# A change to a kernel

A Trainium2 kernel in raw Bass. Each change is traced through the code before it is run; then its result is given, and at the end why.

## The inputs

From the reference program:

~~~python
D_MODEL = 1024
BATCH = 1
SEQ = 256
DEPTH = 1
CHUNK = 64
RET_HEADS = 8
RET_QK_DIM = 64
RET_V_DIM = 128
DSA_HEADS = 8
DSA_HEAD_DIM = 64
DSA_KV_LATENT = 128
IDX_HEADS = 8
IDX_DIM = 64
IDX_TOPK = 256
Q_BLOCK = 128
N_BUCKETS = 32
MAX_DISTANCE = 128
N_GROUPS = 4
EXPERTS_PER_GROUP = 4
N_EXPERTS = N_GROUPS * EXPERTS_PER_GROUP
EXPERT_FF = 256
EXPERT_TOPK = 2
MOE_BLOCK = 4096
ROPE_BASE = 10000.0
NORM_EPS = 1e-6
GN_EPS = 1e-5
IN_SPLITS = (RET_HEADS * RET_QK_DIM, RET_HEADS * RET_QK_DIM, RET_HEADS * RET_V_DIM, RET_HEADS * RET_V_DIM,
             DSA_HEADS * DSA_HEAD_DIM, DSA_KV_LATENT, IDX_HEADS * IDX_DIM, IDX_DIM, IDX_HEADS)
D_IN = sum(IN_SPLITS)
MOBA_HEADS = 8
MOBA_HEAD_DIM = 64
MOBA_WIDTH = MOBA_HEADS * MOBA_HEAD_DIM
MOBA_BLOCK = 256
MOBA_TOPK = 3
MOBA_QCHUNK = 128
HGRN_HEADS = 4
HGRN_KDIM = 128
HGRN_VDIM = 128
HGRN_WIDTH = HGRN_HEADS * HGRN_VDIM
HGRN_CHUNK = 64
LOG_DECAY_MASK = -1e4
EXP_CLIP = 30.0
REL_BUCKETS = 32
REL_MAX_DIST = 2048
def setup_inputs(seed=0):
    out = dict(first_inputs(seed))
    for name, value in second_inputs(seed + 1).items():
        if name != "x":
            out[name + "_2"] = value
    return out
def setup_inputs(seed=0):
    import zlib
    import numpy as np
    out = dict(_drawn_inputs(seed))
    spreads = {}
    factors = {'b_ada': 6.07,
     'norm_mix_g': 3.943,
     'ret_gn_g': 7.783,
     'dsa_kv_norm_g': 8.0,
     'rel_bias': 3.607,
     'b_gate': 8.0,
     'norm_ffn_g': 3.242,
     'b_group_router': 8.0,
     'b_expert_router': 8.0,
     'q_norm_gain_2': 8.0,
     'k_norm_gain_2': 8.0,
     'hgrn_out_gain_2': 4.115,
     'rel_bias_2': 5.686}
    for name, (base, spread) in spreads.items():
        noise = np.random.default_rng([zlib.crc32(name.encode()), seed]).standard_normal(out[name].shape)
        drawn = base * np.exp(spread * noise) if base else spread * noise
        out[name] = jnp.asarray(drawn.astype(out[name].dtype))
    for name, factor in factors.items():
        out[name] = (out[name] * factor).astype(out[name].dtype)
    return out
~~~

## The kernel

This version passes the check below. Parts that the changes do not touch are left out, as marked.

~~~python
import math
from contextlib import ExitStack
import numpy as np
import concourse.bass as bass
from concourse import mybir
F32 = mybir.dt.float32
F32R = mybir.dt.float32r
U8 = mybir.dt.uint8
I32 = mybir.dt.int32
ALU = mybir.AluOpType
ACT = mybir.ActivationFunctionType
AX = mybir.AxisListType
# ... lines 13 to 15 left out
NEG = -1e30
# ... lines 17 to 23 stand in the diff
    def __call__(self, *key):
# ... lines 25 to 27 left out
    def at(self, *key):
        return self.sem, self.counts[key] if self.known else 1
# ... lines 30 to 34 left out
    def wait_ge(self, sem, n):
        if self.passed.get(id(sem), 0) < n:
            self.passed[id(sem)] = n
            self.eng.wait_ge(sem, n)
# ... lines 39 to 73 left out
AT = {p: i for i, p in enumerate(PIECES)}
# ... lines 75 to 108 left out
def tensors(nc, ctx):
# ... lines 110 to 112 left out
        at = -(-nc.sbuf_base // 32) * 32
        return sb(name, shape), nc.alloc_sbuf_tensor_at("s_" + name + "r", shape, F32R, offset=at)
    T = Names()
    PB = [ctx.enter_context(nc.psum_tensor(f"p_{i}", [128, 512], F32)) for i in range(8)]
    T.PZ, T.PT, T.PM = PB[0:4], PB[4:6], PB[6:8]
    T.raw, T.lo = sb2("raw", [128, NRAW, HC])
    T.hi = sb("hi", [128, NHL, HC], F32R)
    T.Ah, T.Al = sb("Ah", [128, 8, 256], F32R), sb("Al", [128, 8, 256], F32R)
    T.Bh, T.Bl = sb("Bh", [128, 8, 256], F32R), sb("Bl", [128, 8, 256], F32R)
    T.Ch, T.Cl = sb("Ch", [128, 4, 256], F32R), sb("Cl", [128, 4, 256], F32R)
    T.X = sb("X", [128, 2, 1024])
    T.ZC01, zc_r = sb2("ZC", [128, 2048])
    T.ZC = [T.ZC01[:, 1024 * j:1024 * j + 1024].rearrange("p (t d) -> p t d", t=2) for j in range(2)]
    T.GS, gs_r = sb2("GS", [128, 2, 2, 1024])
    T.RGS = sb("RGS", [128, 2, 1024])
    T.T12, t12_r = sb2("T12", [128, 2048])
    T.T1, T.T2 = (T.T12[:, 1024 * j:1024 * j + 1024].rearrange("p (k t) -> p k t", k=4) for j in range(2))
    T.BI = sb("BI", [128, 3072])
    T.L, l_r = sb2("L", [128, 2048])
    T.PP, pp_r = sb2("PP", [128, 2048])
    T.YR = sb("YR", [128, 2048])
    T.blob = sb("blob", [128, BLOB])
    T.masks = sb("masks", [128, 8, 128], U8)
    T.G1, T.G2 = sb("G1", [128, 1024]), sb("G2", [128, 1024])
    T.VC = sb("VC", [128, 80])
    T.CS = sb("CS", [128, 8, 32])
    T.SN = sb("SN", [128, 512])
    T.WR, T.RB = sb("WR", [128, 8, 20]), sb("RB", [128, 20])
    T.mc, T.mcols = sb("mc", [128, 2, 16]), sb("mcols", [128, 4, 8])
    T.ones, T.mhalf = sb("ones", [128, 128]), sb("mhalf", [128, 32])
    T.st = sb("st", [128, 512])
    T.SM = sb("SM", [128, 1536])
    T.KV, T.IK = (T.SM[:, 256 * j:256 * j + 256].rearrange("p (t d) -> p t d", t=2) for j in range(2))
    T.IW, T.DV = sb("IW", [128, 2, 8]), T.SM[:, 1280:1408].rearrange("p (t d) -> p t d", t=2)
    T.LT, T.IKT, T.DKT = T.SM[:, 512:768], T.SM[:, 768:1024], T.SM[:, 1024:1280]
    T.rl, T.gi = sb("rl", [128, 2, 20]), sb("gi", [1, 4], I32)
    T.hid, T.sg = sb("hid", [128, 2, 2, 256]), sb("sg", [128, 2, 256])
    sg = T.sg[:, :, :].rearrange("p t d -> p (t d)")
    T.VR, T.VRC, T.WKV = sg[:, 0:128], sg[0:8, 128:256], sg[:, 256:448]
    T.tab = sb("tab", [33, 16])
    T.ident = T.blob[:, EYE:EYE + 128]
    T.rope_c = T.blob[:, ROPE_C:ROPE_C + 128].rearrange("p (t d) -> p t d", t=2)
    T.rope_s = T.blob[:, ROPE_S:ROPE_S + 128].rearrange("p (t d) -> p t d", t=2)
    T.adm = T.blob[:, ADM:ADM + 512].rearrange("p (t s) -> p t s", t=2)
    T.rev4, T.rev16 = T.blob[:, REV:REV + 4], T.blob[:, REV + 4:REV + 20]
    T.oh = T.PP[0:33, 0:1022].rearrange("p (a j) -> p a j", a=2)
    T.wt = T.hid[0:8, :, :, :].rearrange("p a b c -> p (a b c)")[:, 0:1022].rearrange("p (a j) -> p a j", a=2)
    T.XR = T.YR[:, :].rearrange("p (t d) -> p t d", t=2)
    T.sns = [T.L[:, 512 * n:512 * n + 512] for n in range(4)]
    T.uF = T.L[:, :].rearrange("p (k t) -> p k t", k=8)
    T.uF2 = T.YR[:, :].rearrange("p (k t) -> p k t", k=8)
    T.g_mix, T.g_ffn, T.g_ret, T.g_in2 = T.VC[:, 8:16], T.VC[:, 16:24], T.VC[:, 24:32], T.VC[:, 32:40]
    T.g_hg, T.g_kvn, T.g_qn, T.g_kn = T.VC[:, 40:44], T.VC[:, 44:45], T.VC[:, 45:46], T.VC[:, 46:47]
    T.mb = T.VC[:, 47:79].rearrange("p (m c) -> p m c", m=4)
    T.sc = T.PP[:, 0:512].rearrange("p (t s) -> p t s", t=2)
    T.W = T.PP[:, 512:1536].rearrange("p (b t s) -> p b t s", b=2, t=2)
    T.RV = T.YR[:, :].rearrange("p (t d) -> p t d", t=2)
    T.YO = T.L[:, :].rearrange("p (t d) -> p t d", t=2)
    T.Dv = T.BI[:, :].rearrange("p (h t) -> p h t", h=8)
    T.M = T.GS[:, 1, :, :]
    T.junk = T.PP[:, :].rearrange("p (t d) -> p t d", t=2)
# ... lines 174 to 189 stand in the diff
    T.PL = [[T.SM[:, 0:512], T.SM[:, 512:1024]], [T.SN[:, :], T.SM[:, 1024:1536]]]
    T.fA, T.fS = T.L[:, 0:1024].rearrange("p (h t) -> p h t", h=4), T.L[:, 1024:2048].rearrange("p (h t) -> p h t", h=4)
    T.qks = [(T.PP[:, 0:512].rearrange("p (h t) -> p h t", h=4), T.PP[:, 1024:2048].rearrange("p (h t) -> p h t", h=4)),
             (T.GS[:, 0, 0, 0:512].rearrange("p (h t) -> p h t", h=4), T.GS[:, 0, 1, :].rearrange("p (h t) -> p h t", h=4))]
    T.SC = T.BI[:, 0:1536].rearrange("p (a h t) -> p a h t", a=3, h=4)
    T.sgw = T.hid[:, :, :, :].rearrange("p a b c -> p a (b c)")
    T.BV = T.YR[:, 0:1024].rearrange("p (t d) -> p t d", t=2)
    T.YB = T.YR[:, 1024:2048].rearrange("p (t d) -> p t d", t=2)
    T.agc = T.RGS[:, 1, :].rearrange("p (k t) -> p k t", k=4)
    T.AV = T.G1[:, :].rearrange("p (t d) -> p t d", t=2)
    T.scr = [nc.dram_tensor(f"scr{a}", [8, 511], F32, kind="Internal").ap() for a in range(2)]
    T.turn_bank = {}
    return T
def bias_view(T, tt):
    ns = 128 * (tt + 1)
    c0 = 0 if tt == 0 else 1024
    return T.BI[:, c0:c0 + 8 * ns].rearrange("p (h s) -> p h s", h=8)[:, :, ::-1]
def logit_view(T, tt):
# ... lines 208 to 227 stand in the diff
    gs = T.GS[:, :, :, :].rearrange("p w t d -> p (w t d)")
    slot = i % 4 if i < 8 else i % 2 if i < 20 else i - 16
    return [gs[:, 0:2048], gs[:, 2048:4096], T.T12[:, :], T.ZC01[:, :], T.RGS[:, :, :].rearrange("p t d -> p (t d)"),
            T.L[:, :], T.T12[:, :], T.BI[:, 1024:3072]][slot].rearrange("p (k n) -> p k n", k=4)
def signals(nc, ctx):
    S = Names()
    S.every = []
# ... lines 235 to 242 left out
    S.raw_in = [land(f"raw{j}") for j in range(NRAW)]
    S.ada_in = [land(f"ada{j}") for j in range(8)]
    S.c_in, S.eye_in, S.x_in, S.rows_in = land("c"), land("eye"), land("x"), land("rows")
    S.blob_in, S.onehot_in, S.tab_in, S.wkv_in, S.route_in = land("blob"), land("onehot"), land("tab"), land("wkv"), land("route")
    S.table_out, S.gain_in = land("table"), land("gain")
    S.bias_in = [[land(f"bias{a}{tt}") for tt in range(2)] for a in range(2)]
    S.decay_in, S.gate_bias_in = land("decay"), land("gatebias")
    S.p_in, S.masks_in, S.final_gain_in, S.out_done = land("p"), land("masks"), land("fg"), land("out")
    S.slots_in = land("slots")
    S.piece, S.turned, S.ada = of("pe_piece"), of("pe_turned"), of("pe_ada")
    S.pe_head, S.pe_tables, S.pe_dsa, S.pe_ret = of("pe_head"), of("pe_tables"), of("pe_dsa"), of("pe_ret")
    S.pe_route, S.pe_hgrn, S.pe_moba = of("pe_route"), of("pe_hgrn"), of("pe_moba")
    S.pe_gather, S.pe_rows = of("pe_gather"), of("pe_rows")
    S.hi, S.act_head, S.act_cols, S.act_ada = of("act_hi"), of("act_head"), of("act_cols"), of("act_ada")
    S.act_dsa, S.act_copy, S.act_ret, S.act_gate = of("act_dsa"), of("act_copy"), of("act_ret"), of("act_gate")
# ... lines 258 to 276 left out
def sp_program(sp, T, S, I, out):
# ... lines 278 to 286 left out
    def ada(i):
# ... lines 288 to 300 left out
        slot = i % 4 if i < 8 else i % 2 if i < 20 else i - 16
# ... lines 302 to 364 left out
def pool_program(pool, T, S, I):
# ... lines 366 to 401 left out
    def scale(tt):
        Lv = logit_view(T, tt)
        q.wait_ge(*S.dve_dsa.at("rc", tt))
# ... lines 405 to 408 left out
    pool.dma_start(T.BI[:, :], I["decay"]).then_inc(*S.decay_in(0))
    scale(1)
    q.wait_ge(*ada_used(S, 19))
    for w in range(2):
        for tt in range(2):
            pool.dma_start(T.GS[:, w, tt, :], I["b_gate"][:, 1024 * w:1024 * w + 1024].broadcast_to([128, 1024])).then_inc(*S.gate_bias_in(0))
# ... lines 415 to 421 left out
    pool.tensor_scalar(st[:, 8:10], st[:, 480:482], 1e-6, None, ALU.add).then_inc(*S.pool_res("first half"))
    q.wait_ge(*S.pool_res.at("first half"))
# ... lines 424 to 426 left out
    pool.tensor_tensor(st[:, 10:12], st[:, 8:10], T.mhalf[:, 0:2], ALU.pow).then_inc(*S.pool_res("rstd"))
# ... lines 428 to 434 stand in the diff
    rstd(S.pool_moe, ("r1",), 500, 496, 2, 1024.0, 1e-6)
# ... lines 436 to 444 left out
    for tt in range(2):
        per = 4 // (tt + 1)
        q.wait_ge(*S.dve_moba.at("rc", tt))
# ... lines 448 to 451 left out
def pe_program(pe, T, S):
    q = Seat(pe)
    PZ, PT, PM, ident = T.PZ, T.PT, T.PM, T.ident
    z_free = [[], [], [], []]
    t_free, m_free, turns = [None, None], [None, None], [0]
    def mm3(o, xh, xl, wh, wl, start, stop):
        pe.matmul(o, xh, wh, start=start, stop=False)
        pe.matmul(o, xh, wl, start=False, stop=False)
        return pe.matmul(o, xl, wh, start=False, stop=stop)
# ... lines 461 to 469 left out
    def piece(name, h, x, cols, hs, turned=False, banks=None):
        xh, xl = x
        banks = banks or PZ[2 * PAIR[name]:2 * PAIR[name] + 2]
        i = AT[name, h]
        wh, wl = wview(i, 2)
        q.wait_ge(*low_done(S, i))
        q.wait_ge(*S.dve_cols.at(*cols(h)))
        for tt in range(2):
            if h == 0:
                bank_ready(tt, banks)
            first, last = h == 0, h == hs - 1
            for c in range(2 * tt, 2 * tt + 2) if turned else ():
                o = banks[tt][:, 256 * (c % 2):256 * (c % 2) + 256]
                for j in range(2):
                    k = 2 * h + j
                    r = mm3(o, wh[:, j, 128 * c:128 * c + 128], wl[:, j, 128 * c:128 * c + 128], xh[:, k, :], xl[:, k, :],
                            first and j == 0 and c % 2 == 0, last and j == 1 and c % 2 == 1)
            for j in range(2) if not turned else ():
                k = 2 * h + j
                r = mm3(banks[tt][:, :], xh[:, k, tt * 128:tt * 128 + 128], xl[:, k, tt * 128:tt * 128 + 128], wh[:, j, :], wl[:, j, :],
                        first and j == 0, last and j == 1)
            r.then_inc(*S.piece(name, h, tt))
# ... lines 492 to 494 left out
    def turn_bank(*key):
        b = turns[0] % 2
        turns[0] += 1
        T.turn_bank[key] = b
        if t_free[b]:
            q.wait_ge(*t_free[b])
        return b
# ... lines 502 to 570 left out
    def dsa_out(tt):
        Pv = prob_view(T, tt)
        last = 2 * (tt + 1) - 1
# ... lines 574 to 864 left out
    router(1, range(4, 8)).then_inc(*S.pe_route("logits"))
    ple(1, 0, PZ[2])
    tri = T.rc[:, TRI:TRI + 128]
# ... lines 868 to 878 stand in the diff
    ada_spread(11)
    q.wait_ge(*m_free[0])
    ple(0, 1, PM[0])
    def gather(o, k, s0, n):
        for tt in range(2):
            for rows in (T.X2h, T.X2l):
                r = pe.matmul(o, rows[:, tt, 128 * k:128 * k + 128], T.P[:, tt, s0:s0 + n], start=tt == 0 and rows is T.X2h, stop=tt == 1 and rows is T.X2l)
        return r
    def gathered(k):
        return S.act_gather if k % 2 else S.dve_gather
    q.wait_ge(*S.dve_gather.at("rows", 1))
    q.wait_ge(*S.dve_route.at("P", 1))
    for z in range(4):
        if z in (0, 2):
# ... lines 893 to 904 stand in the diff
        q.wait_ge(*low_done(S, i))
        for b, s in enumerate(chunks_of(n)):
            for j in range(2):
# ... lines 908 to 917 stand in the diff
        for b in range(len(chunks_of(n))):
# ... lines 919 to 923 left out
    def down(n, h, cs, key):
        xh, xl = half(n)
# ... lines 926 to 934 stand in the diff
    def rows_back(s, c):
        q.wait_ge(*S.dve_rows.at("lo", s, c))
        q.wait_ge(*S.dve_route.at("back"))
# ... lines 938 to 946 stand in the diff
        q.wait_ge(*S.act_gather.at("hi", h))
        q.wait_ge(*S.dve_gather.at("lo", h))
        up_piece(0, h)
# ... lines 950 to 956 stand in the diff
            r.then_inc(*S.pe_route("gates"))
# ... lines 958 to 966 stand in the diff
        if n == 0:
            q.wait_ge(*gathered(2).at("big", 2))
            for tt in range(2):
                r = pe.transpose(PZ[2][:, 128 * tt:128 * tt + 128], T.dest[:, tt, :].broadcast_to([128, 128]), ident)
            r.then_inc(*S.pe_route("places"))
        up_piece(n + 1, 2)
# ... lines 973 to 996 stand in the diff
        q.wait_ge(*S.dve_moe.at("x3", min(k0 // 2, 2), 1))
# ... lines 998 to 1076 left out
    def moba_out(tt):
        Pv = prob_view(T, tt)
        last = 2 * (tt + 1) - 1
# ... lines 1080 to 1175 left out
def act_program(act, T, S):
# ... lines 1177 to 1187 left out
    def his_to(end):
        his(end - split[0])
# ... lines 1190 to 1278 left out
    scale, shift = T.mc[:, 0, 0:8], T.mcols[:, 0, :]
# ... lines 1280 to 1375 left out
    def squares(done, key, src, junk, c, n, tt, scale=1.0):
        s = slice(512 * n, 512 * n + 512)
        act.activation(junk[:, tt, s], src[:, tt, s], ACT.Square, scale=scale, accum_out=st[:, c + 2 * n + tt:c + 2 * n + tt + 1]).then_inc(*done(*key, n, tt))
# ... lines 1379 to 1383 left out
    for k0 in (0, 2):
        p2 = turned_bank("x", k0)
        act.activation(T.uF2[:, k0:k0 + 2, :], p2, ACT.Copy).then_inc(*S.act_cols("x", k0))
# ... lines 1387 to 1390 left out
    act.activation(T.uF2[:, 4:8, 0:128], T.PT[T.turn_bank["x row", 0]][:, :].rearrange("p (k t) -> p k t", k=4), ACT.Copy).then_inc(*S.act_cols("x row", 0))
    first_squares(1, 1)
    ada_copy(11)
    scale, shift = T.mc[:, 0, 8:16], T.mcols[:, 2, :]
    for tt in range(2):
        q.wait_ge(*S.pool_res.at("rstd"))
        act.activation(T.X2h[:, tt, :], T.X[:, tt, :], ACT.Copy, scale=st[:, 10 + tt:11 + tt]).then_inc(*S.act_gather("rows", tt))
    ge, ev = st[:, 330:338].rearrange("p (t n) -> p t n", t=2), T.BI[:, 68:70].rearrange("p (t n) -> p t n", t=2)
    q.wait_ge(*S.dve_route.at("ge"))
    act.activation(ge, ge, ACT.Exp).then_inc(*S.act_route("ge"))
    for n, tt, bank in ((0, 0, T.PZ[0]), (1, 0, T.PZ[2]), (1, 1, T.PT[T.turn_bank.get(("ple",), 0)]), (0, 1, T.PM[0])):
        q.wait_ge(*S.piece.at("pl", n, tt))
        if (n, tt) == (0, 1):
            q.wait_ge(*S.ada.at("s", 11))
        act.activation(T.PL[tt][n], bank[:, :], ACT.Copy).then_inc(*S.act_ple("pl", n, tt))
    def big_full(z):
# ... lines 1407 to 1426 stand in the diff
    big_full(3)
    big_high(1)
    his_to(AT["up0", 2])
    big_high(2), big_high(3)
# ... lines 1431 to 1439 stand in the diff
            q.wait_ge(*S.piece.at(f"up{n}", 3, 0 if len(chunks_of(n)) == 2 and b == 0 else 1))
            if n:
                q.wait_ge(*S.dve_moe.at("hid", n - 1, min(b, len(chunks_of(n - 1)) - 1)))
            act.activation(T.sg[:, b, :], bank[:, 0:256], ACT.Silu).then_inc(*S.act_moe("silu", n, b))
    def hid_high(n):
        ns = 128 * len(chunks_of(n))
        q.wait_ge(*S.turned.at("hid", n))
# ... lines 1447 to 1469 stand in the diff
    cols_scaled("u3", 0, T.Ah, T.g_in2), cols_scaled("u3", 2, T.Ah, T.g_in2)
    his(1)
    cols_scaled("u3", 4, T.Ah, T.g_in2)
    his(1)
    cols_scaled("u3", 6, T.Ah, T.g_in2)
# ... lines 1475 to 1483 left out
    def heads(key, ready, src, dst, fn, sc):
        for i in range(2):
            q.wait_ge(*S.dve_hgrn.at(ready, i))
            act.activation(dst[:, 2 * i:2 * i + 2, :], src[:, 2 * i:2 * i + 2, :], fn, scale=sc).then_inc(*S.act_hgrn(key, i))
    def copy_normed(name, dst, bank):
        q.wait_ge(*S.piece.at(name, 3, 0))
        act.activation(dst, bank[:, :], ACT.Copy, scale=T.r2[:, 0:1]).then_inc(*S.act_copy(name))
    def moba_high(tt):
        q.wait_ge(*S.dve_moba.at("y", tt))
        act.activation(T.Bh[:, 0:4, 128 * tt:128 * tt + 128], T.sgw[:, tt, :].rearrange("p (j t) -> p j t", j=4), ACT.Copy).then_inc(*S.act_cols("ya", tt))
    def silu_normed(name, dst):
        for tt in range(2):
            q.wait_ge(*S.piece.at(name, 3, tt))
            act.activation(dst(tt), banks(name)[tt][:, :], ACT.Silu, scale=T.r2[:, tt:tt + 1]).then_inc(*S.act_moba(name, tt))
# ... lines 1498 to 1586 left out
def dve_program(dve, T, S):
# ... lines 1588 to 1672 left out
    def scores(tt, g, before):
        ns = 128 * (tt + 1)
        o = T.sc[:, tt, 0:ns]
        last = before
        for par in range(2):
            rv = T.L[:, 512 * par:512 * par + 512].rearrange("p (h s) -> p h s", h=2)[:, :, 0:ns]
            q.wait_ge(*S.act_dsa.at("relu", tt, g, par))
            for j in range(2):
# ... lines 1681 to 1687 left out
                last = key
# ... lines 1689 to 1712 left out
    def rope(name, z):
        q.wait_ge(*S.blob_in.at(0))
        for tt in range(2):
# ... lines 1716 to 1718 left out
            cc = T.rope_c[:, tt, :].unsqueeze(1).broadcast_to([128, 8, 64]).rearrange("p h (a d) -> p h a d", a=2)
# ... lines 1720 to 1748 left out
    scale, shift = T.mc[:, 0, 0:8], T.mcols[:, 0, :]
# ... lines 1750 to 1951 left out
    scale, shift = T.mc[:, 0, 8:16], T.mcols[:, 2, :]
# ... lines 1953 to 1958 left out
    def first_max(step, val, n, rev, m, k, km, o, ready):
        q.wait_ge(*S.dve_route.at(*ready))
        dve.tensor_reduce(m, val, AX.X, ALU.max).then_inc(*S.dve_route(step, 0))
        q.wait_ge(*S.dve_route.at(step, 0))
        dve.tensor_tensor(k, val, bc(m, n), ALU.is_equal).then_inc(*S.dve_route(step, 1))
        q.wait_ge(*S.dve_route.at(step, 1))
        dve.tensor_tensor(k, k, rev.unsqueeze(1).broadcast_to([128, 2, n]), ALU.mult).then_inc(*S.dve_route(step, 2))
        q.wait_ge(*S.dve_route.at(step, 2))
        dve.tensor_reduce(km, k, AX.X, ALU.max).then_inc(*S.dve_route(step, 3))
        q.wait_ge(*S.dve_route.at(step, 3))
        dve.tensor_tensor(o, k, bc(km, n), ALU.is_equal).then_inc(*S.dve_route(step, 4))
    def rows_low(tt):
        q.wait_ge(*S.act_gather.at("rows", tt))
        dve.scalar_tensor_tensor(out=T.X2l[:, tt, :], in0=T.X[:, tt, :], scalar=st[:, 10 + tt:11 + tt], in1=T.X2h[:, tt, :].bitcast(F32),
                                 op0=ALU.mult, op1=ALU.subtract).then_inc(*S.dve_gather("rows", tt))
# ... lines 1974 to 1976 left out
    gm, go = v2(304, 1), T.go
    q.wait_ge(*S.pe_route.at("logits"))
    q.wait_ge(*S.pool_res.at("rstd"))
    q.wait_ge(*S.dve_route.at("shift"))
# ... lines 1981 to 1983 left out
    first_max("group", gl, 4, T.rev4, gm, v2(306, 4), v2(314, 1), go, ("logits",))
    ge, gs, big, em = v2(330, 4), v2(338, 1), v2(340, 4), v2(348, 16)
    dve.tensor_tensor(ge, gl, bc(gm, 4), ALU.subtract).then_inc(*S.dve_route("ge"))
    q.wait_ge(*S.dve_route.at("group", 4))
    dve.tensor_scalar(big, go, 1e30, -1e30, ALU.mult, ALU.add).then_inc(*S.dve_route("big"))
# ... lines 1989 to 2007 stand in the diff
    dve.tensor_reduce(rank, more, AX.X, ALU.add).then_inc(*S.dve_route("rank"))
    q.wait_ge(*S.dve_route.at("rank"))
# ... lines 2010 to 2049 stand in the diff
    lows_to(AT["up0", 1])
# ... lines 2051 to 2055 left out
    lows_to(AT["up1", 0])
    q.wait_ge(*S.act_route.at("ge"))
    dve.tensor_reduce(gs, ge, AX.X, ALU.add).then_inc(*S.dve_route("gs"))
# ... lines 2059 to 2061 left out
    q.wait_ge(*S.dve_route.at("first", 4))
# ... lines 2063 to 2065 left out
    ev, dn, wv = v3(68, 1), v3(70, 1), v3(72, 1)
    dve.tensor_tensor(ev, m2, m1, ALU.subtract).then_inc(*S.dve_route("ev"))
    q.wait_ge(*S.act_route.at("ev"))
    q.wait_ge(*S.dve_route.at("gs"))
    dve.scalar_tensor_tensor(out=dn, in0=ev, scalar=1.0, in1=gs, op0=ALU.add, op1=ALU.mult).then_inc(*S.dve_route("dn"))
    q.wait_ge(*S.dve_route.at("dn"))
    dve.reciprocal(wv, dn).then_inc(*S.dve_route("wv"))
    q.wait_ge(*S.dve_route.at("second", 4))
# ... lines 2074 to 2076 left out
    own = T.BI[:, 400:408].rearrange("p (t j) -> p t j", t=2)
    by_rank, in_rank = T.BI[:, 408:440].rearrange("p (t r g) -> p t r g", t=2, r=4), T.BI[:, 440:448].rearrange("p (t r) -> p t r", t=2)
    for tt in range(2):
        dve.tensor_tensor(by_rank[:, tt, :, :], own_rank.rearrange("p g r -> p r g"), go[:, tt, :].unsqueeze(1).broadcast_to([128, 4, 4]), ALU.mult).then_inc(*S.dve_route("by rank", tt))
    q.wait_ge(*S.dve_route.at("both"))
    dve.tensor_reduce(own, o2.rearrange("p t (g j) -> p t j g", g=4), AX.X, ALU.add).then_inc(*S.dve_route("own"))
    q.wait_ge(*S.dve_route.at("by rank", 1))
    dve.tensor_reduce(in_rank, by_rank, AX.X, ALU.add).then_inc(*S.dve_route("in rank"))
    q.wait_ge(*S.dve_route.at("own"))
    dve.tensor_tensor(own, own, bc(wv, 4), ALU.mult).then_inc(*S.dve_route("own gates"))
    q.wait_ge(*S.dve_route.at("own gates"))
    q.wait_ge(*S.dve_route.at("in rank"))
# ... lines 2089 to 2103 stand in the diff
        for b, (s, bank) in enumerate(zip(chunks_of(n), up_banks(T, n))):
            q.wait_ge(*S.act_moe.at("silu", n, b))
            dve.scalar_tensor_tensor(out=T.hid[:, n % 2, b, :], in0=T.sg[:, b, :], scalar=T.gslot[:, s, n:n + 1], in1=bank[:, 256:512],
                                     op0=ALU.mult, op1=ALU.mult).then_inc(*S.dve_moe("hid", n, b))
    def hid_low(n):
        ns = 128 * len(chunks_of(n))
# ... lines 2110 to 2112 left out
        dve.tensor_tensor(T.Cl[:, ks, 0:ns], src, T.Ch[:, ks, 0:ns].bitcast(F32), ALU.subtract).then_inc(*S.dve_moe("lo", n))
# ... lines 2114 to 2131 stand in the diff
            q.wait_ge(*S.dve_ada.at(11))
            q.wait_ge(*S.dve_gather.at("rows", 1))
            dve.tensor_tensor(T.gated, T.G2[:, 0:512], T.gain[:, 0:512], ALU.mult).then_inc(*S.dve_moe("gated gain"))
            for tt in range(2):
                dve.tensor_tensor(T.X3[:, tt, 0:512], T.X[:, tt, 0:512], T.gain[:, 0:512], ALU.mult).then_inc(*S.dve_moe("gained"))
        if n == 0:
            q.wait_ge(*S.masks_in.at(0))
            dve.tensor_copy(T.masks[:, :, :], T.G1[:, :].rearrange("p (l t) -> p l t", l=8)).then_inc(*S.dve_moe("masks"))
# ... lines 2140 to 2149 stand in the diff
        dve.tensor_tensor(T.X3[:, tt, c], T.X3[:, tt, c], T.ZC[0][:, tt, c], ALU.add).then_inc(*S.dve_moe("x3", j, tt))
# ... lines 2151 to 2157 stand in the diff
    def residual(n, tt):
        c = slice(512 * n, 512 * n + 512)
        q.wait_ge(*S.dve_moe.at("gy", n, tt))
        dve.tensor_tensor(T.X[:, tt, c], T.X[:, tt, c], T.ZC[n][:, tt, :], ALU.add).then_inc(*S.dve_moe("x", n, tt))
        if n:
            q.wait_ge(*S.dve_moe.at("x", n, tt))
            dve.tensor_tensor(T.X3[:, tt, c], T.X[:, tt, c], T.gain[:, c], ALU.mult).then_inc(*S.dve_moe("x3", 2, tt))
# ... lines 2165 to 2397 left out
def constants():
# ... lines 2399 to 2428 left out
    onehot[b1, 0, np.arange(511)] = 1
    onehot[b2, 1, np.arange(511)] = 1
    masks = np.zeros((128, 8, 128), np.float32)
# ... lines 2432 to 2435 left out
        masks[:, lv, :] = (a // (2 * b) == c // (2 * b)) & (a // b % 2 == 0) & (c // b % 2 == 1)
# ... lines 2437 to 2446 stand in the diff
_REST = ["x", "c", "b_ada", "norm_mix_g", "ret_gn_g", "dsa_kv_norm_g", "rel_bias", "b_gate", "norm_ffn_g", "b_group_router",
# ... lines 2448 to 2467 left out
~~~

## The check

Each version is built for the chip and then run in the instruction-level simulator with its race detector on. The run must end, and the outputs must be finite and agree with the reference within bounds. A version can fail by a data race, a semaphore race, a deadlock, NaN or inf, wrong values, a read of memory that it has not written, or a refusal by the build. The simulator fills memory that was never written with NaN and refuses most reads of bytes that still belong to an earlier tile.

## Change 1, to the kernel above

~~~diff
--- before.py
+++ after.py
@@ -17,7 +17,7 @@
 TAKEN = -3e38
 EYE, ROPE_C, ROPE_S, ADM, REV = 0, 128, 256, 384, 896
 BLOB = 916
-TRI, SLOT, RANK, LAYOUT, OWN4, ROWS, RCONST = 0, 128, 512, 516, 524, 528, 531
+TRI, SLOT, RANK, LAYOUT, OWN4, ROWS, RCONST = 0, 128, 384, 388, 396, 400, 402
 class Signal:
     def __init__(self, sem, step):
         self.sem, self.step, self.n, self.counts, self.known = sem, step, 0, {}, False
@@ -174,16 +174,15 @@
     gs = T.GS[:, :, :, :].rearrange("p w t d -> p (w t d)")
     T.rc = gs[:, 1024:1024 + RCONST]
     gs_r = gs_r[:, :, :, :].rearrange("p w t d -> p (w t d)")
-    T.P = gs_r[:, 2048:2816].rearrange("p (t s) -> p t s", t=2)
-    T.PT3 = [gs_r[:, c:c + 256] for c in (2816, 3072, 3328)]
+    T.P = gs_r[:, 2048:2560].rearrange("p (t s) -> p t s", t=2)
+    T.PT3 = [gs_r[:, c:c + 256] for c in (2816, 3072)]
     T.pr = gs[:, 0:512].rearrange("p (t d) -> p t d", t=2)
     T.X2h = pp_r[:, :].rearrange("p (t d) -> p t d", t=2)
     T.X2l = zc_r[:, :].rearrange("p (t d) -> p t d", t=2)
     T.go, T.dest = T.st[:, 316:324].rearrange("p (t n) -> p t n", t=2), T.BI[:, 116:118].rearrange("p (t o) -> p t o", o=1)
     T.gl = T.BI[:, 160:192].rearrange("p (t r j) -> p t r j", t=2, r=4)
-    T.gslot = T.BI[:, 192:240].rearrange("p (c j) -> p c j", c=3)
-    ah, al = (a[:, :, :].rearrange("p k t -> p (k t)")[:, 1024:2048] for a in (T.Ah, T.Al))
-    T.Yh, T.Yl = [l_r[:, 0:1024], t12_r[:, 0:1024], ah], [l_r[:, 1024:2048], t12_r[:, 1024:2048], al]
+    T.gslot = T.BI[:, 192:224].rearrange("p (c j) -> p c j", c=2)
+    T.Yh, T.Yl = [l_r[:, 0:1024], t12_r[:, 0:1024]], [l_r[:, 1024:2048], t12_r[:, 1024:2048]]
     T.X3 = T.PP[:, :].rearrange("p (t d) -> p t d", t=2)
     T.gain, T.gated = T.BI[:, 1024:2048], T.YR[:, 0:512]
     T.r1, T.r2, T.r2row = T.st[:, 500:502], T.st[:, 506:508], T.sg[:, 0, :]
@@ -208,20 +207,19 @@
     return T.L[:, 0:1024 * (tt + 1)].rearrange("p (h s) -> p h s", h=8)
 def prob_view(T, tt):
     return T.PP[:, 0:1024 * (tt + 1)].rearrange("p (h s) -> p h s", h=8)
-def third(T):
-    return tuple(a[:, 0:4, :].rearrange("p k t -> p (k t)") for a in (T.Ah, T.Al))
 def full_place(T, k):
-    return T.L[:, 256 * k:256 * k + 256], T.T12[:, 128 * k:128 * k + 128]
+    return T.L[:, 256 * k:256 * k + 256]
 def slots_of(T, s, k):
-    if s < 2:
-        return T.Bh[:, k, 128 * s:128 * s + 128], T.Bl[:, k, 128 * s:128 * s + 128]
-    return tuple(a[:, 128 * k:128 * k + 128] for a in third(T))
+    return T.Bh[:, k, 128 * s:128 * s + 128], T.Bl[:, k, 128 * s:128 * s + 128]
 def up_banks(T, n):
     if n < 4:
         return T.PT if n % 2 else T.PM
     return [T.PM[0]] if n == 4 else [T.PT[(n - 5) % 2]]
 def chunks_of(n):
-    return (0, 1) if n < 4 else (1,) if n < 8 else (2,)
+    return (0, 1) if n < 4 else (0,) if n < 8 else (1,)
+CHUNK_FIRST, CHUNK_LAST = (0, 0), (7, 15)
+def down_bank(T, s, c):
+    return T.PZ[2 * (s == 0) + c]
 def out_bank(T, half, tt):
     return (T.PM if half else T.PZ[2:4])[tt]
 def ada_place(T, i):
@@ -428,7 +426,7 @@
     q.wait_ge(*S.dve_moe.at("hid", 15, 0))
     for tt in range(2):
         pool.memset(T.SC[:, tt, :, :], 0.0).then_inc(*S.pool_hgrn("zero", tt))
-    q.wait_ge(*S.pe_rows.at(1, 1))
+    q.wait_ge(*S.pe_rows.at(0, 1))
     pool.memset(T.fS, 1.0).then_inc(*S.pool_hgrn("S"))
     q.wait_ge(*S.dve_moe.at("norm2"))
     pool.tensor_tensor(T.r2, st[:, 504:506], T.mhalf[:, 0:2], ALU.pow).then_inc(*S.pool_moe("r2"))
@@ -868,11 +866,11 @@
     q.wait_ge(*S.slots_in.at(0))
     q.wait_ge(*S.dve_route.at("group", 4))
     q.wait_ge(*S.dve_res.at("gained", 1, 1))
+    pe.matmul(PZ[3][:, 8:12], T.ones[:, :], T.go[:, 0, :], start=True, stop=False)
+    pe.matmul(PZ[3][:, 8:12], T.ones[:, :], T.go[:, 1, :], start=False, stop=True).then_inc(*S.pe_route("sizes"))
     pe.matmul(PZ[3][:, 0:4], tri, T.go[:, 0, :], start=True, stop=True)
     pe.matmul(PZ[3][:, 4:8], T.ones[:, :], T.go[:, 0, :], start=True, stop=False)
-    pe.matmul(PZ[3][:, 4:8], tri, T.go[:, 1, :], start=False, stop=True)
-    pe.matmul(PZ[3][:, 8:12], T.ones[:, :], T.go[:, 0, :], start=True, stop=False)
-    pe.matmul(PZ[3][:, 8:12], T.ones[:, :], T.go[:, 1, :], start=False, stop=True).then_inc(*S.pe_route("ranks"))
+    pe.matmul(PZ[3][:, 4:8], tri, T.go[:, 1, :], start=False, stop=True).then_inc(*S.pe_route("ranks"))
     b = turn_bank("ple")
     ple(1, 1, PT[b])
     t_free[b] = S.act_ple.at("pl", 1, 1)
@@ -893,12 +891,6 @@
             q.wait_ge(*S.act_ple.at("pl", z // 2, 0))
         gather(PZ[z][:, 0:256], 2 * z, 0, 256)
         gather(PZ[z][:, 256:512], 2 * z + 1, 0, 256).then_inc(*S.pe_gather("big", z))
-    def gather_third():
-        for z in range(2):
-            q.wait_ge(*gathered(z).at("big", z))
-            for k in range(4 * z, 4 * z + 4):
-                r = gather(PZ[z][:, 128 * (k % 4):128 * (k % 4) + 128], k, 256, 128)
-            r.then_inc(*S.pe_gather("third", z))
     def up_piece(n, h):
         i = AT[f"up{n}", h]
         wh, wl = wview(i, 2)
@@ -908,10 +900,7 @@
                 k = 2 * h + j
                 xh, xl = slots_of(T, s, k)
                 r = mm3(up_banks(T, n)[b][:, :], xh, xl, wh[:, j, :], wl[:, j, :], h == 0 and j == 0, h == 3 and j == 1)
-            if s:
-                r.then_inc(*S.piece(f"up{n}", h, 1))
-            else:
-                r.then_inc(*S.piece(f"up{n}", h, 0))
+            r.then_inc(*S.piece(f"up{n}", h, b + 2 - len(chunks_of(n))))
     def hidden_cols(n):
         q.wait_ge(*S.dve_moe.at("hid", n, len(chunks_of(n)) - 1))
         bank = up_banks(T, n)[0]
@@ -926,9 +915,9 @@
         i = AT[f"dn{n}", h]
         q.wait_ge(*low_done(S, i))
         for b, s in enumerate(chunks_of(n)):
-            first, last = ((0, 3), (0, 7), (8, 15))[s]
+            first, last = CHUNK_FIRST[s], CHUNK_LAST[s]
             for c in cs:
-                r = mm3(PZ[2 * (s == 1) + c][:, :], xh[:, h, 128 * b:128 * b + 128], xl[:, h, 128 * b:128 * b + 128],
+                r = mm3(down_bank(T, s, c)[:, :], xh[:, h, 128 * b:128 * b + 128], xl[:, h, 128 * b:128 * b + 128],
                         T.hi[:, i % NHL, 512 * c:512 * c + 512], T.lo[:, i % NRAW, 512 * c:512 * c + 512], n == first and h == 0, n == last and h == 1)
         if key:
             r.then_inc(*S.piece(*key))
@@ -938,9 +927,8 @@
         for tt in range(2):
             o, p = out_bank(T, c, tt)[:, :], T.PT3[s][:, 128 * tt:128 * tt + 128]
             pe.matmul(o, p, T.Yh[s][:, 512 * c:512 * c + 512], start=s == 0, stop=False)
-            r = pe.matmul(o, p, T.Yl[s][:, 512 * c:512 * c + 512], start=False, stop=s == 2)
+            r = pe.matmul(o, p, T.Yl[s][:, 512 * c:512 * c + 512], start=False, stop=s == 1)
         r.then_inc(*S.pe_rows(s, c))
-    gather_third()
     q.wait_ge(*S.act_ple.at("pl", 0, 1))
     q.wait_ge(*S.dve_ada.at(11))
     for h in range(4):
@@ -950,7 +938,7 @@
         if h == 3:
             q.wait_ge(*S.dve_route.at("gates", 1))
             q.wait_ge(*t_free[0])
-            for s in range(3):
+            for s in range(2):
                 for tt in range(2):
                     r = pe.matmul(PT[0][:, 16 * s:16 * s + 16], T.P[:, tt, 128 * s:128 * s + 128].bitcast(F32), T.gl[:, tt, :, :].rearrange("p r j -> p (r j)"),
                                   start=tt == 0, stop=tt == 1)
@@ -958,9 +946,6 @@
     q.wait_ge(*S.dve_route.at("by slot"))
     q.wait_ge(*t_free[1])
     for n in range(15):
-        if n == 7:
-            q.wait_ge(*S.act_gather.at("third"))
-            q.wait_ge(*S.dve_gather.at("third"))
         up_piece(n + 1, 0)
         up_piece(n + 1, 1)
         hidden_cols(n)
@@ -973,24 +958,21 @@
         up_piece(n + 1, 3)
         q.wait_ge(*S.dve_moe.at("lo", n))
         if n == 0:
-            q.wait_ge(*S.act_gather.at("full", 7))
-            q.wait_ge(*S.dve_gather.at("full", 3))
             q.wait_ge(*S.dve_route.at("back"))
-        if n == 8:
-            q.wait_ge(*S.dve_rows.at("lo", 0, 1))
         down(n, 0, (0, 1), (f"dn{n}", 0, 1))
         down(n, 1, (0, 1), (f"dn{n}", 1, 1))
+    q.wait_ge(*S.dve_rows.at("lo", 0, 1))
+    rows_back(0, 0)
     hidden_cols(15)
-    q.wait_ge(*S.dve_rows.at("lo", 1, 1))
-    rows_back(0, 0), rows_back(1, 0)
+    rows_back(0, 1)
     q.wait_ge(*S.dve_moe.at("lo", 15))
     for c in range(2):
         down(15, 0, (c,), None)
         down(15, 1, (c,), ("dn15", c, 1))
-    rows_back(2, 0)
-    rows_back(0, 1), rows_back(1, 1), rows_back(2, 1)
+    rows_back(1, 0)
+    rows_back(1, 1)
     m_free[0] = m_free[1] = S.dve_moe.at("gy", 1, 1)
-    z_free[0] = z_free[1] = [S.dve_rows.at("lo", 2, 1)]
+    z_free[0] = z_free[1] = [S.dve_rows.at("lo", 1, 1)]
     z_free[2] = z_free[3] = [S.dve_moe.at("gy", 0, 1)]
     t_free[0] = t_free[1] = S.dve_moe.at("lo", 15)
     def u3_cols(k0):
@@ -1407,20 +1389,13 @@
         q.wait_ge(*S.pe_gather.at("big", z))
         for j in range(2):
             k = 2 * z + j
-            act.activation(full_place(T, k)[0], T.PZ[z][:, 256 * j:256 * j + 256], ACT.Identity, bias=shift[:, k:k + 1], scale=scale[:, k:k + 1]).then_inc(*S.act_gather("big", z))
+            act.activation(full_place(T, k), T.PZ[z][:, 256 * j:256 * j + 256], ACT.Identity, bias=shift[:, k:k + 1], scale=scale[:, k:k + 1]).then_inc(*S.act_gather("big", z))
     def big_high(z):
         if z % 2:
             q.wait_ge(*S.act_gather.at("big", z))
         else:
             q.wait_ge(*S.dve_gather.at("big", z))
         act.activation(T.Bh[:, 2 * z:2 * z + 2, :], T.L[:, 512 * z:512 * z + 512].rearrange("p (k t) -> p k t", k=2), ACT.Copy).then_inc(*S.act_gather("hi", z))
-    def third_full(k):
-        q.wait_ge(*S.pe_gather.at("third", 1))
-        act.activation(full_place(T, k)[1], T.PZ[k // 4][:, 128 * (k % 4):128 * (k % 4) + 128], ACT.Identity, bias=shift[:, k:k + 1], scale=scale[:, k:k + 1]).then_inc(*S.act_gather("full", k))
-    def third_high():
-        q.wait_ge(*S.act_gather.at("full", 7))
-        q.wait_ge(*S.dve_gather.at("full", 3))
-        act.activation(third(T)[0], T.T12[:, 0:1024], ACT.Copy).then_inc(*S.act_gather("third"))
     big_full(1)
     big_high(0)
     his_to(AT["up0", 1])
@@ -1431,9 +1406,6 @@
     his_to(AT["up1", 0])
     q.wait_ge(*S.dve_route.at("ev"))
     act.activation(ev, ev, ACT.Exp).then_inc(*S.act_route("ev"))
-    his_to(AT["up1", 1])
-    for k in range(4, 8):
-        third_full(k)
     his_to(AT["up1", 2])
     def silu(n):
         for b, bank in enumerate(up_banks(T, n)):
@@ -1447,23 +1419,20 @@
         src = up_banks(T, n)[0][:, :].rearrange("p (k t) -> p k t", k=2)[:, :, 0:ns]
         act.activation(T.Ch[:, 2 * (n % 2):2 * (n % 2) + 2, 0:ns], src, ACT.Copy).then_inc(*S.act_moe("ch", n))
     def rows_out(s, c):
-        q.wait_ge(*S.piece.at(f"dn{(3, 7, 15)[s]}", c if s == 2 else 1, 1))
-        act.activation(T.Yh[s][:, 512 * c:512 * c + 512], T.PZ[2 * (s == 1) + c][:, :], ACT.Copy).then_inc(*S.act_rows("hi", s, c))
+        q.wait_ge(*S.piece.at(f"dn{CHUNK_LAST[s]}", c if s else 1, 1))
+        act.activation(T.Yh[s][:, 512 * c:512 * c + 512], down_bank(T, s, c)[:, :], ACT.Copy).then_inc(*S.act_rows("hi", s, c))
     for n in range(15):
         silu(n)
-        if n in (4, 8):
+        if n == 8:
             his(1)
-            s = n // 4 - 1
-            rows_out(s, 0), rows_out(s, 1)
+            rows_out(0, 0), rows_out(0, 1)
         his_to(AT[f"up{n + 1}", 3] + 1)
         hid_high(n)
-        if n == 1:
-            third_high()
         his_to(AT[f"up{n + 2}", 2] if n < 14 else AT["dn15", 1] + 1)
     silu(15)
     hid_high(15)
     his_to(AT["bq", 2])
-    rows_out(2, 0), rows_out(2, 1)
+    rows_out(1, 0), rows_out(1, 1)
     def sums(key, src, junk, c, n, tt):
         q.wait_ge(*S.dve_moe.at(*((key, n + 1, tt) if key == "x3" else (key, n, tt))))
         squares(S.act_moe, ("sq " + key,), src, junk, c, n, tt)
@@ -1989,19 +1958,17 @@
     q.wait_ge(*S.dve_route.at("big"))
     dve.tensor_tensor(em.rearrange("p t (g j) -> p t g j", g=4), el.rearrange("p t (g j) -> p t g j", g=4),
                       big.unsqueeze(3).broadcast_to([128, 2, 4, 4]), ALU.add).then_inc(*S.dve_route("em"))
-    rows_low(1)
     size, places = T.PZ[3][:, 8:12], T.PZ[3][:, 0:8].rearrange("p (t g) -> p t g", t=2)
     w = T.BI[:, 240:400]
     key, rank = w[:, 0:4], w[:, 4:8]
     more, own_rank = w[:, 8:24].rearrange("p (g h) -> p g h", g=4), w[:, 24:40].rearrange("p (g r) -> p g r", g=4)
-    parts, side = w[:, 40:72].rearrange("p (a g r) -> p a g r", a=2, g=4), w[:, 72:80].rearrange("p (a g) -> p a g", a=2)
-    mine = w[:, 80:96].rearrange("p (t a g) -> p t a g", t=2, a=2)
-    order, turns = w[0:1, 96:112].rearrange("p (r g) -> p r g", r=4), w[0:1, 112:116]
+    parts, side = w[:, 40:72].rearrange("p (a g r) -> p a g r", a=2, g=4), w[:, 72:84].rearrange("p (a g) -> p a g", a=3)
+    mine = w[:, 84:108].rearrange("p (t a g) -> p t a g", t=2, a=3)
+    order, turns = w[0:1, 108:124].rearrange("p (r g) -> p r g", r=4), w[0:1, 124:128]
+    sized, of_rank, past = w[:, 128:144].rearrange("p (r g) -> p r g", r=4), w[:, 144:146], w[:, 148:156].rearrange("p (t g) -> p t g", t=2)
     layout = T.rc[:, LAYOUT:LAYOUT + 8].rearrange("p (a r) -> p a r", a=2)
-    q.wait_ge(*S.pe_route.at("ranks"))
+    q.wait_ge(*S.pe_route.at("sizes"))
     dve.scalar_tensor_tensor(out=key, in0=size, scalar=8.0, in1=T.rev4, op0=ALU.mult, op1=ALU.add).then_inc(*S.dve_route("key"))
-    dve.tensor_tensor(mine[:, :, 0, :], places, go, ALU.mult).then_inc(*S.dve_route("own place"))
-    dve.tensor_copy(mine[:, :, 1, :], go).then_inc(*S.dve_route("own group"))
     q.wait_ge(*S.dve_route.at("key"))
     dve.tensor_tensor(more, key.unsqueeze(1).broadcast_to([128, 4, 4]), key.unsqueeze(2).broadcast_to([128, 4, 4]), ALU.is_gt).then_inc(*S.dve_route("more"))
     q.wait_ge(*S.dve_route.at("more"))
@@ -2010,40 +1977,47 @@
     dve.tensor_tensor(own_rank, rank.unsqueeze(2).broadcast_to([128, 4, 4]), T.rc[:, RANK:RANK + 4].unsqueeze(1).broadcast_to([128, 4, 4]),
                       ALU.is_equal).then_inc(*S.dve_route("own rank"))
     q.wait_ge(*S.dve_route.at("own rank"))
+    dve.tensor_tensor(order, own_rank[0:1, :, :].rearrange("p g r -> p r g"), T.rc[0:1, OWN4:OWN4 + 4].unsqueeze(1).broadcast_to([1, 4, 4]),
+                      ALU.mult).then_inc(*S.dve_route("order parts"))
+    dve.tensor_tensor(sized, own_rank.rearrange("p g r -> p r g"), size.unsqueeze(1).broadcast_to([128, 4, 4]), ALU.mult).then_inc(*S.dve_route("sized"))
+    q.wait_ge(*S.dve_route.at("order parts"))
+    dve.tensor_reduce(turns, order, AX.X, ALU.add).then_inc(*S.dve_route("turns"))
+    q.wait_ge(*S.dve_route.at("sized"))
+    dve.tensor_reduce(of_rank[:, 0:1], sized[:, 1:2, :], AX.XY, ALU.add).then_inc(*S.dve_route("second"))
+    dve.tensor_reduce(of_rank[:, 1:2], sized[:, 1:3, :], AX.XY, ALU.add).then_inc(*S.dve_route("second and third"))
+    q.wait_ge(*S.dve_route.at("turns"))
+    dve.tensor_scalar(T.gi[0:1, 0:4], turns, 1.0, None, ALU.mult).then_inc(*S.dve_route("order"))
     for a in range(2):
         dve.tensor_tensor(parts[:, a, :, :], own_rank, layout[:, a, :].unsqueeze(1).broadcast_to([128, 4, 4]), ALU.mult).then_inc(*S.dve_route("parts", a))
-    dve.tensor_tensor(order, own_rank[0:1, :, :].rearrange("p g r -> p r g"), T.rc[0:1, OWN4:OWN4 + 4].unsqueeze(1).broadcast_to([1, 4, 4]),
-                      ALU.mult).then_inc(*S.dve_route("order parts"))
+    q.wait_ge(*S.pe_route.at("ranks"))
+    dve.tensor_tensor(mine[:, :, 0, :], places, go, ALU.mult).then_inc(*S.dve_route("own place"))
+    q.wait_ge(*S.dve_route.at("second"))
+    dve.tensor_scalar(past, places, of_rank[:, 0:1], 127.5, ALU.add, ALU.is_gt).then_inc(*S.dve_route("past"))
     q.wait_ge(*S.dve_route.at("parts", 1))
-    dve.tensor_reduce(side, parts, AX.X, ALU.add).then_inc(*S.dve_route("side"))
-    q.wait_ge(*S.dve_route.at("order parts"))
-    dve.tensor_reduce(turns, order, AX.X, ALU.add).then_inc(*S.dve_route("turns"))
-    q.wait_ge(*S.dve_route.at("side"))
-    dve.tensor_tensor(mine, mine, side.unsqueeze(1).broadcast_to([128, 2, 2, 4]), ALU.mult).then_inc(*S.dve_route("sides"))
-    q.wait_ge(*S.dve_route.at("turns"))
-    dve.tensor_scalar(T.gi[0:1, 0:4], turns, 1.0, None, ALU.mult).then_inc(*S.dve_route("order"))
+    dve.tensor_reduce(side[:, 0:2, :], parts, AX.X, ALU.add).then_inc(*S.dve_route("side"))
+    q.wait_ge(*S.dve_route.at("second and third"))
+    dve.tensor_scalar(side[:, 2, :], own_rank[:, :, 0], of_rank[:, 1:2], None, ALU.mult).then_inc(*S.dve_route("jump"))
+    dve.tensor_copy(mine[:, :, 1, :], go).then_inc(*S.dve_route("own group"))
+    q.wait_ge(*S.dve_route.at("past"))
+    dve.tensor_tensor(mine[:, :, 2, :], past, go, ALU.mult).then_inc(*S.dve_route("own past"))
+    q.wait_ge(*S.dve_route.at("own past"))
+    dve.tensor_tensor(mine, mine, side.unsqueeze(1).broadcast_to([128, 2, 3, 4]), ALU.mult).then_inc(*S.dve_route("sides"))
     q.wait_ge(*S.dve_route.at("sides"))
     dve.tensor_reduce(T.dest[:, :, 0], mine, AX.XY, ALU.add).then_inc(*S.dve_route("dest"))
     q.wait_ge(*S.dve_route.at("dest"))
     for tt in range(2):
-        dve.tensor_scalar(T.P[:, tt, :], T.rc[:, SLOT:SLOT + 384], T.dest[:, tt, :], None, ALU.is_equal).then_inc(*S.dve_route("P", tt))
+        dve.tensor_scalar(T.P[:, tt, :], T.rc[:, SLOT:SLOT + 256], T.dest[:, tt, :], None, ALU.is_equal).then_inc(*S.dve_route("P", tt))
+    rows_low(1)
     ada_end(11)
     def big_full(z):
         q.wait_ge(*S.pe_gather.at("big", z))
         for j in range(2):
             k = 2 * z + j
-            dve.tensor_scalar(full_place(T, k)[0], T.PZ[z][:, 256 * j:256 * j + 256], scale[:, k:k + 1], shift[:, k:k + 1], ALU.mult, ALU.add).then_inc(*S.dve_gather("big", z))
+            dve.tensor_scalar(full_place(T, k), T.PZ[z][:, 256 * j:256 * j + 256], scale[:, k:k + 1], shift[:, k:k + 1], ALU.mult, ALU.add).then_inc(*S.dve_gather("big", z))
     def big_low(z):
         q.wait_ge(*S.act_gather.at("hi", z))
         dve.tensor_tensor(T.Bl[:, 2 * z:2 * z + 2, :], T.L[:, 512 * z:512 * z + 512].rearrange("p (k t) -> p k t", k=2),
                           T.Bh[:, 2 * z:2 * z + 2, :].bitcast(F32), ALU.subtract).then_inc(*S.dve_gather("lo", z))
-    def third_full(k):
-        q.wait_ge(*S.pe_gather.at("third", 0))
-        dve.tensor_scalar(full_place(T, k)[1], T.PZ[k // 4][:, 128 * (k % 4):128 * (k % 4) + 128], scale[:, k:k + 1], shift[:, k:k + 1], ALU.mult, ALU.add).then_inc(*S.dve_gather("full", k))
-    def third_low():
-        hi, lo = third(T)
-        q.wait_ge(*S.act_gather.at("third"))
-        dve.tensor_tensor(lo, T.T12[:, 0:1024], hi.bitcast(F32), ALU.subtract).then_inc(*S.dve_gather("third"))
     big_full(0)
     big_full(2)
     big_low(0)
@@ -2089,15 +2063,13 @@
     for tt in range(2):
         dve.tensor_tensor(T.gl[:, tt, :, :], own[:, tt, :].unsqueeze(1).broadcast_to([128, 4, 4]), in_rank[:, tt, :].unsqueeze(2).broadcast_to([128, 4, 4]),
                           ALU.mult).then_inc(*S.dve_route("gates", tt))
-    for k in range(4):
-        third_full(k)
     lows_to(AT["up1", 1])
     q.wait_ge(*S.pe_route.at("gates"))
-    dve.tensor_copy(T.gslot, T.PT[0][:, 0:48].rearrange("p (c j) -> p c j", c=3)).then_inc(*S.dve_route("by slot"))
+    dve.tensor_copy(T.gslot, T.PT[0][:, 0:32].rearrange("p (c j) -> p c j", c=2)).then_inc(*S.dve_route("by slot"))
     lows_to(AT["up1", 2])
     def places_back():
         q.wait_ge(*S.pe_route.at("places"))
-        for s in range(3):
+        for s in range(2):
             dve.tensor_scalar(T.PT3[s], T.PZ[2][:, 0:256], T.rc[:, ROWS + s:ROWS + s + 1], None, ALU.is_equal).then_inc(*S.dve_route("back"))
     def hidden(n):
         q.wait_ge(*S.dve_route.at("by slot"))
@@ -2114,18 +2086,15 @@
     def rows_out(s, c):
         cc = slice(512 * c, 512 * c + 512)
         q.wait_ge(*S.act_rows.at("hi", s, c))
-        dve.tensor_tensor(T.Yl[s][:, cc], T.PZ[2 * (s == 1) + c][:, :], T.Yh[s][:, cc].bitcast(F32), ALU.subtract).then_inc(*S.dve_rows("lo", s, c))
+        dve.tensor_tensor(T.Yl[s][:, cc], down_bank(T, s, c)[:, :], T.Yh[s][:, cc].bitcast(F32), ALU.subtract).then_inc(*S.dve_rows("lo", s, c))
     for n in range(15):
         hidden(n)
-        if n in (4, 8):
-            s = n // 4 - 1
-            rows_out(s, 0), rows_out(s, 1)
+        if n == 8:
+            rows_out(0, 0), rows_out(0, 1)
         lows_to(AT[f"up{n + 1}", 3] + 1)
         if n == 0:
             places_back()
         hid_low(n)
-        if n == 1:
-            third_low()
         lows_to(AT[f"up{n + 2}", 2] if n < 14 else AT["dn15", 1] + 1)
         if n == 2:
             q.wait_ge(*S.final_gain_in.at(0))
@@ -2140,10 +2109,10 @@
     hidden(15)
     hid_low(15)
     lows_to(AT["bq", 2])
-    rows_out(2, 0), rows_out(2, 1)
+    rows_out(1, 0), rows_out(1, 1)
     def rows_in(j, tt):
         c = slice(256 * j, 256 * j + 256)
-        q.wait_ge(*S.pe_rows.at(2, 0))
+        q.wait_ge(*S.pe_rows.at(1, 0))
         q.wait_ge(*S.dve_moe.at("gained"))
         dve.tensor_tensor(T.ZC[0][:, tt, c], T.gated[:, c], out_bank(T, 0, tt)[:, c], ALU.mult).then_inc(*S.dve_moe("gated", j, tt))
         q.wait_ge(*S.dve_moe.at("gated", j, tt))
@@ -2151,7 +2120,7 @@
     def gated(n, tt):
         c = slice(512 * n, 512 * n + 512)
         if n:
-            q.wait_ge(*S.pe_rows.at(2, 1))
+            q.wait_ge(*S.pe_rows.at(1, 1))
         else:
             q.wait_ge(*S.dve_moe.at("x3", 1, tt))
         dve.tensor_tensor(T.ZC[n][:, tt, :], T.G2[:, c], out_bank(T, n, tt)[:, :], ALU.mult).then_inc(*S.dve_moe("gy", n, tt))
@@ -2437,10 +2406,10 @@
     onehot = np.ascontiguousarray(onehot[:, :, ::-1])
     slots = np.zeros((128, RCONST), np.float32)
     slots[:, TRI:TRI + 128] = p[:, None] < p[None, :]
-    slots[:, SLOT:SLOT + 384] = np.arange(384)
+    slots[:, SLOT:SLOT + 256] = np.arange(256)
     slots[:, RANK:RANK + 4], slots[:, OWN4:OWN4 + 4] = np.arange(4), 4 * np.arange(4)
-    slots[:, LAYOUT:LAYOUT + 8] = [1, -1, 1, -1, 0, 255, 256, 383]
-    slots[:, ROWS:ROWS + 3] = p[:, None] + 128 * np.arange(3)
+    slots[:, LAYOUT:LAYOUT + 8] = [1, -1, 1, -1, 0, 127, 128, 255]
+    slots[:, ROWS:ROWS + 2] = p[:, None] + 128 * np.arange(2)
     return {"slots": slots, "blob": blob, "decay": decay, "onehot": onehot, "masks": masks.reshape(128, 1024)}
 _FLAT = ["w_ada", "w_in", "w_dsa_kv_up", "w_ret_out", "w_dsa_out", "w_gate", "w_o", "w_group_router", "w_expert_router",
          "w_exp_gate", "w_exp_up", "w_exp_down", "w_in_2", "w_up_a_2", "w_up_b_2", "w_out_2", "w_ple_2", "w_ple_gate_2"]
~~~

### Trace

1. Hunks in order.
- RCONST and the `rc` offsets shrink, with 256 slot columns and two row columns.
- `T.P` is 2x256, `PT3` has two tiles, `gslot` two chunks, and `Yh`/`Yl` two pairs (L, T12).
- `third` is gone. `chunks_of` is (0,1), (0,), (1,), and `down_bank` puts chunk 0 in PZ[2:4] and chunk 1 in PZ[0:2].
- Pool waits `pe_rows.at(0, 1)` before writing `fS`.
- PE computes sizes first in PZ[3][:, 8:12] with its own signal, then ranks in PZ[3][:, 0:8].
- `gather_third` and its waits go. `up_piece` increments by b, and `rows_back` is reordered.
- ACT drops the third chunk, and `rows_out(0)` runs at n == 8.
- DVE gets new place arithmetic (`sized`, `of_rank`, `past`, jump), a later `rows_low(1)` and two-chunk loops.
- The constants match the new layout.

2. Constants. TRI is 0..127, SLOT 128..383, RANK 384..387, LAYOUT 388..395, OWN4 396..399, ROWS 400..401, so RCONST is 402. `rc` covers gs columns 1024..1425. P ends at 2560, and PT3 covers 2816..3071 and 3072..3327. Nothing overlaps.

3. Scratch. In `w` (160 columns), side is 72:84 (3x4), mine 84:108 (2x3x4), order 108:124, turns 124:128, sized 128:144, of_rank 144:146, past 148:156. `own` starts at BI 400, where w ends. The pieces are disjoint.

4. Does the placement give each token its own slot? Take sizes s0>=s1>=s2>=s3 with sum 256. Rank 1 fills 127 downwards, rank 2 fills 128 upwards, rank 3 fills 255 downwards, and rank 0 fills 0 upwards. A rank 0 place p with p + s1 > 127.5 gains s1 + s2. With sizes 100, 60, 50, 46, p = 67 stays at 67. p = 68 becomes 178, just after rank 2's last slot 177. p = 99 becomes 209, and rank 3 starts at 210. With sizes 256, 0, 0, 0, p = 128 stays 128. `sized[:, 1:2]` is s1 and `sized[:, 1:3]` is s1+s2, as needed. The map is a bijection and the values are exact.

5. Same-engine hazards. `past` waits "second", `own past` waits "past", and `sides` waits "own past". That last count comes after side, jump, own place and own group on the same counter. The key ("second",) and the keys ("second", i) are different argument tuples. `past` has one PSUM tensor and an SBUF pointer scalar, which is legal. `sized` has one PSUM and one SBUF input, also legal.

6. Experts. For n=0, chunks 0 and 1 use PM, and pieces are signalled 0 then 1. For n=5, chunk (0,) has b=0 and signals 0+2-1 = 1. For n=15, chunk (1,) signals 1. `silu` waits 0 only with two chunks and b == 0. Gates are zero outside a token's own rank, so chunk 1 accumulating n=0..3 and 8..15 is right. Starts are at n=0, and stops at 7 and 15 match CHUNK_LAST.

7. Do the removed waits expose PZ? The first down writes PZ[0..3]. Before it, `up_piece(0, h)` waited `act_gather.at("hi", h)` and `dve_gather.at("lo", h)` for h up to 3, which follow all four `big_full` reads. PZ[2] is also read by `places_back`, and the wait on "back" covers that. The removed n == 8 wait guarded reuse of PZ[0:2] by the old chunk 2. Chunk 1 now owns these banks from n=0, so no reuse is left.

8. Tail. `dve_rows.at("lo", 0, 1)` precedes `rows_back(0, 0)` into PZ[2:4], where chunk 0 was evacuated. `rows_back(0, 1)` goes to PM, whose last user was n=4. `pe_rows` counts run (0,0), (0,1), (1,0), (1,1). `rows_in` waits the third, and PE then writes PM while DVE reads PZ[2:4], so the banks differ. Pool's `fS` is L 1024:2048, which is Yl[0], last read by `rows_back(0, 1)`: matched. Later writers of T12 (now Yh[1]/Yl[1]) stand in lines left out.

9. `rows_low(1)` moves behind P. PE waits both `dve_gather.at("rows", 1)` and "P", 1 before gathering, so the move only shifts time. No circular wait appears.

10. The sizes/ranks split. PE issues `pe.matmul(PZ[3][:, 8:12], ..., stop=True).then_inc(*S.pe_route("sizes"))`, then at once three matmuls into PZ[3][:, 0:4] and [:, 4:8], the last with "ranks". No wait stands between them. DVE does `q.wait_ge(*S.pe_route.at("sizes"))`, then `scalar_tensor_tensor(out=key, in0=size, ...)` with `size = T.PZ[3][:, 8:12]`. "sized" reads the same columns later, and `wait_ge` on "ranks" comes only after both. Could something else hold PE back? PE's waits (`slots_in`, "group" 4, "gained") all stand before the sizes matmuls. Could DVE be held past the ranks? Its earlier work waits on nothing that PE does after sizes.

11. The bytes are disjoint: columns 8:12 against 0:8, or bytes 32..47 against 0..31 of each partition. The later start flags clear bits but not the data. The bank and all four quadrants are the same, however. The Trainium skill's page "PSUM — Partial Sum Buffer" says a TensorE write and a VectorE read in one bank and quadrant collide even on disjoint columns, with an error and bad data, and that the guard must be by bank. Before the change the single "ranks" increment followed all five matmuls, so no DVE read of the sizes could meet a PE write. Now nothing orders the `key` read, or the `sized` read, with the rank matmuls.

12. Weighing. The layout arithmetic, chunk accumulation, bank ownership and tail hold. The one fault found is the unordered bank sharing in PZ[3] during the `key` read. It rests on bank granularity, since a purely byte-wise detector would see disjoint columns. The forecast is a PSUM bank conflict between the PE rank matmuls and DVE's read of `size`, with a pass as the main alternative.

Verdict before the run: it fails with a data race (chance of passing: 42 in 100).

### Result

The version failed with a data race.

~~~text
PsumBankConflict: PSUM bank conflict (core 0): DVE READ(p_3) and the earlier PE WRITE(p_3) both use PSUM bank 3, partitions 0-31, and nothing orders them: the earlier instruction is PE instruction #1361 and engine DVE is only synchronized with PE instructions through #1358.
Prior Instruction I-1647 :  PE Matmult out=[dt.float32@p_3_set+4:[[512, 128], [1, 4]]] in=[dt.float32@s_st_set+320:[[512, 128], [1, 4]], dt.float32@s_GS_set+1024:[[4096, 128], [1, 128]]] start_tensor_calc=False stop_tensor_calc=True tile_size=(128, 128) tile_position=(0, 0)  update:S[q_pe_route]++1
Current Instruction I-5757 : DVE TensorScalarPtr wait:S[q_pe_route]>=3 out=[dt.float32@s_BI_set+240:[[3072, 128], [1, 4]]] in=[dt.float32@p_3_set+8:[[512, 128], [1, 4]], 8, dt.float32@s_blob_set+896:[[916, 128], [1, 4]]] op0=AluOpType.mult reverse0=False op1=AluOpType.add reverse1=False apply_transpose=False is_tensor_scalar_addr=False is_scalar_tensor_tensor=True is_tensor_tensor_scan=False negate_second_output=False  update:S[q_dve_route]++1
~~~

## Trying a fix

Steps 10 and 11 found this: DVE #5757's `key` read of `p_3` columns 8:12 follows PE only through #1358, the sizes, while #1361, the last rank matmul, writes columns 4:8. PE must wait for "sized", the last size read, before the ranks; that keeps the early sizes and borrows no bank.

~~~diff
--- before.py
+++ after.py
@@ -869,4 +869,5 @@
     pe.matmul(PZ[3][:, 8:12], T.ones[:, :], T.go[:, 0, :], start=True, stop=False)
     pe.matmul(PZ[3][:, 8:12], T.ones[:, :], T.go[:, 1, :], start=False, stop=True).then_inc(*S.pe_route("sizes"))
+    q.wait_ge(*S.dve_route.at("sized"))
     pe.matmul(PZ[3][:, 0:4], tri, T.go[:, 0, :], start=True, stop=True)
     pe.matmul(PZ[3][:, 4:8], T.ones[:, :], T.go[:, 0, :], start=True, stop=False)
~~~

The count of "sized" on `dve_route` covers the `key` read too, so all three rank matmuls follow both reads, and `places` is read only after "ranks". The new risk is a circular wait, but DVE reaches "sized" with only the sizes from PE, and asks for "ranks" afterwards. What remains is a second fault in the new placement or the tail that the early stop hid, which the trace did not find. A pass is likely. Chance of passing: 84 in 100.

The patched version passed the check.

The run confirms that the wait on "sized" closes the conflict and makes no circular wait; the patched version was not run on a chip. It cures the fault and keeps the early sizes, but gives up overlap: the rank matmuls and `ple(1, 1, PT[b])` now follow `sized`. "PE must wait" is too strict: DVE could wait for "ranks" before `key`, which gives up the early sizes, or the sizes could go to a separate bank that is free at that point. "Only the sizes from PE" overlooks `q.wait_ge(*S.pe_route.at("logits"))`, signalled earlier.

## Why change 1 failed

The deciding rule goes by bank and 32-partition quadrant, as the message and the skill page on PSUM have it, so disjoint columns do not help. Before the change, "ranks" sat on the last of five matmuls, and DVE waited for it before `key`. A chip would be harmed when the accesses overlap: the page reports `PSUM_COLLISION` and wrong read data. That overlap in this kernel is not run.

The trace in hindsight. The forecast was right. Steps 10 and 11 decided it. The slot example in step 4 recounts: 68 + 60 = 128 is past 127.5, and 68 + 110 = 178. Step 12 left open whether the detector works by bytes; the message settles that it works by bank. Step 10's claim that DVE was not held back can be read from the printed lines: PE waits for "group", 4 before the sizes, and from there to `sized` DVE waits on PE only for "sizes". The `sized` read in step 11 is the same hazard, not named by the message; the added wait covers it too. Step 8 left later writers of T12 to left-out lines; the patched version keeps that layout and passed.

To carry over. When one completion signal over several matmuls into a PSUM bank is split so a reader can start sooner, check that no later matmul writes that bank and quadrant while the reader runs, even in other columns.
